# A change to a kernel

A Trainium2 kernel in raw Bass. Each change is traced through the code before it is run; then its result is given, and at the end why.

## The inputs

From the reference program:

~~~python
D_MODEL = 1024
BATCH = 1
SEQ = 512
DEPTH = 1
D_CONV = D_MODEL
CONV_WIDTH = 3
MLA_HEADS = 8
QK_NOPE = 128
QK_ROPE = 64
V_HEAD = 128
Q_LORA = 256
KV_LORA = 128
ROPE_THETA = 10000.0
Q_BLOCK = 128
MEM_LEN = 256
MEM_HEADS = 4
MEM_HEAD_DIM = D_MODEL // MEM_HEADS
N_EXPERTS = 16
EXPERT_FF = 1024
CAPACITY_FACTOR = 2
EPS = 1e-6
IN_COLS = 3 * D_CONV + Q_LORA + KV_LORA + QK_ROPE + 2 * D_MODEL
CHUNK = 64
N_META = 16
POOL_WIDTH = 512
POOL_GROUPS = 4
POOL_GROUP_DIM = POOL_WIDTH // POOL_GROUPS
POOL_WINDOWS = (2, 4, 8, 16)
GLA_HEADS = 4
GLA_DK = 64
GLA_DV = 128
GLA_KEY = GLA_HEADS * GLA_DK
GLA_VAL = GLA_HEADS * GLA_DV
GLA_GATE_RANK = 16
GLA_TAU = 16.0
D_FF = 4 * D_MODEL
IN_SIZES = (POOL_WIDTH, GLA_KEY, GLA_KEY, GLA_VAL, GLA_VAL, GLA_GATE_RANK, D_MODEL, D_MODEL)
N_IN = sum(IN_SIZES)
IN_SPLITS = [int(s) for s in np.cumsum(IN_SIZES)[:-1]]
_drawn_inputs = setup_inputs
def setup_inputs(seed=0):
    out = dict(first_inputs(seed))
    for name, value in second_inputs(seed + 1).items():
        if name != "x":
            out[name + "_2"] = value
    return out
def setup_inputs(seed=0):
    import zlib
    import numpy as np
    out = dict(_drawn_inputs(seed))
    spreads = {}
    factors = {'conv_b': 3.412,
     'q_norm_g': 8.0,
     'kv_norm_g': 8.0,
     'b_gate': 6.712,
     'norm_mem_g': 8.0,
     'norm_memkv_g': 8.0,
     'norm_moe_g': 3.392,
     'b_gate_2': 4.665,
     'gla_norm_2': 4.116}
    for name, (base, spread) in spreads.items():
        noise = np.random.default_rng([zlib.crc32(name.encode()), seed]).standard_normal(out[name].shape)
        drawn = base * np.exp(spread * noise) if base else spread * noise
        out[name] = __import__('jax').numpy.asarray(drawn.astype(out[name].dtype))
    for name, factor in factors.items():
        out[name] = (out[name] * factor).astype(out[name].dtype)
    return out
~~~

## The kernel

This version passes the check below. Parts that the changes do not touch are left out, as marked.

~~~python
from contextlib import ExitStack
import concourse.bass as bass
from concourse import mybir
import numpy as np
F32 = mybir.dt.float32
F32R = mybir.dt.float32r
I32 = mybir.dt.int32
ALU = mybir.AluOpType
ACT = mybir.ActivationFunctionType
AX_X = mybir.AxisListType.X
P = 128
D = 1024
KT = D // P
S = 512
TT = S // P
# ... lines 16 to 25 left out
EXPERTS = 16
CAP = 2 * S // EXPERTS
EPAIRS = EXPERTS // 2
# ... lines 29 to 48 left out
STREAM = [("conv", 12), ("lat", 2), ("glog", 8), ("conv_out", 4), ("mla_out", 4), ("mix_out", 4),
          ("memkv", 8), ("memq", 4), ("mem_out", 4), ("zk", 1), ("zlr", 1),
          ("zq", 1), ("zv", 2), ("za", 2), ("zr", 2), ("zga", 4), ("pool_out", 2), ("zgb", 4),
          ("gla_out", 2), ("w_out", 4), ("ffn", 8 * NFF)]
U0 = {}
_at = 0
for _name, _n in STREAM:
# ... lines 56 to 61 stand in the diff
X_BASE["ffn"] = X_BASE["mix2"] + KT
X_BASE["fin2"] = X_BASE["ffn"] + KT * NFF
NORMS = ["mix1", "mem", "moe", "fin1", "mix2", "ffn", "fin2"]
SPLIT_NORMS = ["mix1", "mem", "mix2", "ffn"]
HN_NORMS = ["mix1", "mem", "moe", "mix2", "ffn"]
Z = {}
for _name in (["k0", "k1", "k2", "k3", "lr0", "lr1", "q0", "q1", "v0", "v1", "vm0", "v2", "v3", "vm1"]
# ... lines 69 to 72 left out
class Marks:
    def __init__(self, sem):
        self.sem, self.count, self.at, self.loop, self.off = sem, 0, {}, None, 0
        self.tile, self.banks = None, {}
    def mark(self, ins, label):
        ins.then_inc(self.sem, 1)
        self.banks[label] = self.tile
        if self.loop is None:
            self.count += 1
            self.at[label] = (self.count, None)
        else:
            self.off += 1
            self.at.setdefault(label, (self.off, self.loop))
# ... lines 86 to 95 left out
def build(nc, t, out):
    with ExitStack() as ctx:
        base = 16512
        arena = ctx.enter_context(nc.sbuf_tensor("arena", [P, 53200], F32))
        def place(name, shape, dtype, offset):
            return nc.alloc_sbuf_tensor_at(name, shape, dtype, offset=offset)
        at = [base]
        def fixed(name, shape, dtype=F32):
            size = int(np.prod(shape[1:])) * 4
            h = place(name, shape, dtype, at[0])
            at[0] += (size + 31) // 32 * 32
            return h
        raw = fixed("raw", [P, RAW, 8 * UC])
        ew_at = at[0]
        w_hi01 = fixed("w_hi01", [P, 2, 8 * UC], F32R)
        w_lo01 = fixed("w_lo01", [P, 2, 8 * UC], F32R)
# ... lines 112 to 118 stand in the diff
        t_at = at[0]
        T = fixed("T", [P, 2, S])
        std_at = at[0]
# ... lines 122 to 130 left out
        gs = fixed("gs", [P, 2, 2])
        std_t = fixed("std_t", [P, TT])
        rstd_t = fixed("rstd_t", [P, TT])
        de = fixed("de", [P, 2, 8])
        R = at[0]
        assert R + 108 * 1024 <= base + 53200 * 4, (R, base + 53200 * 4)
        K = 1024
# ... lines 138 to 176 left out
        TK_hi = place("TK_hi", [P, TT, D], F32R, R + 32 * K)
        TK_lo = place("TK_lo", [P, TT, D], F32R, R + 48 * K)
        sq_fin1 = place("sq_fin1", [P, 4, S], F32, R + 32 * K)
        HF = place("HF", [P, KT, S], F32, R + 64 * K)
# ... lines 181 to 187 stand in the diff
        aff = place("aff", [P, TT, EXPERTS], F32, R + 106 * K + 768)
# ... lines 189 to 195 stand in the diff
        OT = place("OT", [P, 2, S], F32R, std_at)
        H2_hi = place("H2_hi", [P, KT, TOK], F32R, R)
        H2_lo = place("H2_lo", [P, KT, TOK], F32R, R + KT * TOK * 4)
# ... lines 199 to 203 left out
        def second(name, shape, dtype=F32):
            h = place(name, shape, dtype, b2[0])
            b2[0] += int(np.prod(shape[1:])) * 4
# ... lines 207 to 244 left out
        bank = [ctx.enter_context(nc.psum_tensor(f"bank{i}", [P, S], F32)) for i in range(8)]
        def sem(name):
            return ctx.enter_context(nc.semaphore(name))
# ... lines 248 to 266 left out
        x_ready = sem("x_ready")
# ... lines 268 to 316 left out
        router_in = sem("router_in")
        tk_hi_ready = sem("tk_hi_ready")
        tk_lo_ready = sem("tk_lo_ready")
# ... lines 320 to 326 stand in the diff
        xt_ready = sem("xt_ready")
        ot_ready = sem("ot_ready")
        gs_ready = sem("gs_ready")
# ... lines 330 to 332 left out
        xg_ready = sem("xg_ready")
# ... lines 334 to 375 left out
        marks = Marks(pe_done)
# ... lines 377 to 391 left out
            return ew_c[:, s - 10, :] if s < 14 else ew_d[:, s - 14, :]
        def gate_banks(p):
# ... lines 394 to 399 stand in the diff
            return ap.rearrange("p (k n) -> p k n", k=k)
        @block.tensor
        def _(pe):
            mark = marks.mark
            pending = [None] * NB
            n_tile = [0]
            def tile(free):
                b = n_tile[0] % NB
                n_tile[0] += 1
                if pending[b] is not None:
                    pe.wait_ge(*pending[b])
                pending[b] = free
                marks.tile = bank[b]
                return bank[b]
# ... lines 414 to 418 left out
            def mm3(o, lhs, rhs, first, last):
                pe.matmul(o, lhs[0], rhs[0], start=first, stop=False)
                pe.matmul(o, lhs[0], rhs[1], start=False, stop=False)
                return pe.matmul(o, lhs[1], rhs[0], start=False, stop=last)
            def unit(u, kt=8):
                pe.wait_ge(w_lo_ready, u + 1)
                return [dense(w_slot(u, h), kt) for h in (True, False)]
# ... lines 426 to 446 left out
            H = [H_hi, H_lo]
# ... lines 448 to 582 left out
            for h in range(MHEADS):
                if h + 1 < MHEADS:
                    mem_scores(h + 1)
                for j in range(2):
                    o = tile((mpt_1 if j else mpt_0, h + 1))
                    for i in range(TT):
                        pe.wait_ge(mp_ready, 4 * h + i + 1)
                        ins = pe.transpose(o[:, i * P:(i + 1) * P], mp[:, h % 2, i, j * P:(j + 1) * P], ident[:, :])
                    mark(ins, ("mpt", h, j))
                for i in range(2):
                    o = tile((mo_lo_ready, 2 * h + i + 1))
                    for j in range(2):
                        pe.wait_ge(mpt_1 if j else mpt_0, h + 1)
# ... lines 596 to 602 stand in the diff
                    for tt in range(TT):
# ... lines 604 to 650 stand in the diff
                    for tt in range(TT):
                        for part in (TK_hi, TK_lo):
# ... lines 653 to 670 stand in the diff
                                           SG[:, q * 256 + j:(q + 1) * 256:2], ident[:, :])
                    mark(ins, ("xg", p, half))
            def expert_step(p, w, q, lhs, acc):
# ... lines 674 to 693 left out
            def scatter(p, ms):
                for m in ms:
# ... lines 696 to 698 left out
                    if m >= 4:
                        pe.wait_ge(x_ready, 8 * p + 16 + m - 4 + 1)
                    o = bank[4 + m % 4]
                    marks.tile = o
# ... lines 703 to 706 left out
            pe.wait_ge(tk_hi_ready, 8)
            pe.wait_ge(tk_lo_ready, 8)
            pe.wait_ge(pos_ready, 1)
# ... lines 710 to 719 stand in the diff
                for q in range(4):
                    expert_step(p, 1, q, XG, up_banks(p))
                if p:
# ... lines 723 to 730 left out
                if p + 1 < EPAIRS:
# ... lines 732 to 771 left out
            for c in range(2):
                u = U0["zv"] + c
                w = unit(u)
                for j in range(2):
                    o = tile((z_copied, Z[f"v{2 * c + j}"]))
                    for i in range(2):
                        tt = 2 * j + i
# ... lines 779 to 820 left out
            for j in range(2):
                o = tile((kdt_ready, j + 1))
                for a in range(2):
                    tt = 2 * j + a
# ... lines 825 to 894 left out
        def done(eng, label, it=0):
            eng.wait_ge(pe_done, marks.value(label, it))
            return marks.banks.get(label)
        @block.scalar
        def _(act):
# ... lines 900 to 906 left out
            def squares(name, ms=range(KT)):
                n = NORMS.index(name)
                for m in ms:
                    if m >= 4:
                        act.wait_ge(acc_ready, 6 * n + m - 3)
                    if name == "mix1":
                        act.wait_ge(x_in[m // 2], 16)
                    else:
                        act.wait_ge(x_ready, X_BASE[name] + m + 1)
                    act.activation(sq_of(name)[:, (m - 1) % 3 + 1 if m else 0, :], X[:, m, :], ACT.Square).then_inc(sq_ready, 1)
# ... lines 917 to 919 left out
            def his(name, ms=range(KT), dst=H_hi):
                n = HN_NORMS.index(name)
                for m in ms:
                    act.wait_ge(hn_ready, 8 * n + m + 1)
                    act.activation(dst[:, m, :], T[:, m % 2, :], ACT.Copy).then_inc(h_hi_ready, 1)
# ... lines 925 to 935 left out
            act.activation(meta_hi[:, :, :], meta[:, :, :], ACT.Copy).then_inc(meta_hi_ready, 1)
            for i in range(4):
                u = U0["conv"] + 3 * i
                for m in (2 * i, 2 * i + 1):
# ... lines 940 to 942 left out
                    act.activation(V[:, m % 2, 1:S + 1], o[:, :], ACT.Copy).then_inc(xc_copied, 1)
                split_hi(u + 2)
                split_hi(u + 3)
                for m in (2 * i, 2 * i + 1):
                    act.wait_ge(conv_c_ready, m + 1)
                    act.activation(C_hi[:, m, :], T[:, m % 2, :], ACT.Copy).then_inc(c_hi_ready, 1)
                split_hi(u + 4)
            for m, dst in enumerate([cqn[:, 0, :], cqn[:, 1, :], ckvn[:, :], kr[:, :]]):
# ... lines 951 to 953 left out
                act.activation(dst, o[:, :], ACT.Copy).then_inc(lat_copied, 1)
# ... lines 955 to 957 left out
            for m, src in enumerate([cqn[:, 0, :], cqn[:, 1, :], ckvn[:, :]]):
                act.activation(sq[:, m, :], src, ACT.Square).then_inc(lat_sq_ready, 1)
# ... lines 960 to 976 left out
            def heads(it):
                def copy(label, dst, s):
                    o = done(act, label, it)
                    src = o if label != "qrope" else bank[5]
                    act.activation(dst, src[:, :], ACT.Copy).then_inc(s, 1)
# ... lines 982 to 1007 left out
            for i in range(4):
                for m in (2 * i, 2 * i + 1):
                    act.wait_ge(m_ready, m + 1)
                    act.activation(H_hi[:, m, :], G1[:, m, :], ACT.Copy).then_inc(m_hi_ready, 1)
# ... lines 1012 to 1016 left out
            for i in range(4):
                for k in (2 * i, 2 * i + 1):
                    act.wait_ge(mem_n_ready, k + 1)
                    act.activation(MM_hi[:, k, :], memx[:, k, :], ACT.Copy).then_inc(mem_hi_ready, 1)
                split_hi(U0["mix_out"] + i + 2)
            squares("mem")
            for i in range(8):
                for j in range(2):
# ... lines 1025 to 1030 left out
                    act.activation(dst, o[:, 0:UC], ACT.Copy).then_inc(mkv_ready, 1)
# ... lines 1032 to 1037 left out
            for i in range(4):
                for m in (2 * i, 2 * i + 1):
                    o = done(act, ("mq", m))
                    act.activation(mq[:, m, :], o[:, :], ACT.Copy).then_inc(mq_ready, 1)
                split_hi(U0["memq"] + i + 2)
            def mem_exps(h):
                for i in range(TT):
# ... lines 1045 to 1048 left out
                    o = marks.banks[("msc", h, i // 2)]
# ... lines 1050 to 1053 left out
            for h in range(MHEADS):
# ... lines 1055 to 1057 left out
                act.activation(mpt[:, 0, :], o[:, :], ACT.Copy).then_inc(mpt_0, 1)
                for i in range(2):
                    o = done(act, ("mpv", h, i))
# ... lines 1061 to 1078 stand in the diff
                    done(act, ("gather", p, half))
                    act.activation(SG[:, half * S:(half + 1) * S], bank[4 + half][:, :], ACT.Copy,
                                   scale=gs[:, p % 2, 1:2]).then_inc(xt_ready, 1)
            def featured(p):
                for half in range(2):
                    done(act, ("xg", p, half))
                    act.activation(XG[:, 4 * half:4 * half + 4, :],
                                   bank[4 + half][:, :].rearrange("p (a b) -> p a b", a=4), ACT.Copy).then_inc(xg_ready, 1)
            gathered(0)
            featured(0)
            for p in range(EPAIRS):
# ... lines 1090 to 1092 left out
                for half in range(2):
                    done(act, ("at", p, half))
                    act.activation(AT[:, 4 * half:4 * half + 4, :],
                                   up_banks(p)[half][:, :].rearrange("p (a b) -> p a b", a=4), ACT.Copy).then_inc(at_ready, 1)
# ... lines 1097 to 1102 left out
                for half in range(2):
                    act.activation(YO_hi[:, half * S:(half + 1) * S], gate_banks(p)[half][:, :], ACT.Copy,
                                   scale=gs[:, p % 2, 0:1]).then_inc(yo_hi_ready, 1)
            squares("fin1")
            root("fin1")
            act.activation(H2_hi[:, :, 0:META], meta_hi[:, :, :].bitcast(F32), ACT.Copy).then_inc(meta2_ready, 1)
            act.wait_ge(meta_lo_ready, 1)
            act.activation(H2_lo[:, :, 0:META], meta_lo[:, :, :].bitcast(F32), ACT.Copy).then_inc(meta2_ready, 1)
# ... lines 1111 to 1153 left out
            for g in range(4):
                o = done(act, ("pmix", g))
                act.activation(PH_hi[:, g, :], o[:, :], ACT.Copy, scale=vec("pool_scale_2", g)).then_inc(ph_hi_ready, 1)
# ... lines 1157 to 1168 left out
            def gates_b(i):
                for m in (2 * i, 2 * i + 1):
                    z_copy(("zgb", m), f"gb{m}", GB[:, m, :], func=ACT.Sigmoid)
                    if i >= 2:
                        h = m - 4
                        act.wait_ge(og_n_ready, h + 1)
                        act.activation(OG_hi[:, h, :], OG[:, h, :], ACT.Copy).then_inc(og_hi_ready, 1)
# ... lines 1176 to 1194 left out
            for i in range(2):
                for m in range(4 * i, 4 * i + 4):
                    act.wait_ge(y2_ready, m + 1)
                    act.activation(H_hi[:, m, :], GA[:, m, :], ACT.Copy).then_inc(y2_hi_ready, 1)
# ... lines 1199 to 1206 left out
            def hidden(it, last):
                u0 = U0["ffn"]
                for i in range(8):
                    if i < 4:
# ... lines 1211 to 1215 left out
                        for m in (2 * i, 2 * i + 1):
                            act.wait_ge(ff_ready, 8 * it + (m + 1))
                            act.activation(FF_hi[:, m, :], T[:, m % 2, :], ACT.Copy).then_inc(ff_hi_ready, 1)
                    if not (last and i + 2 >= 8):
# ... lines 1220 to 1222 left out
                        act.activation(w_slot(u, True), raw[:, u % RAW, :], ACT.Copy).then_inc(w_hi_ready, 1)
# ... lines 1224 to 1229 left out
        def _(dve):
            steps = [0]
            def link(ins):
                steps[0] += 1
                ins.then_inc(dve_step, 1)
                dve.wait_ge(dve_step, steps[0])
            def rest(dst, src, hi_part):
                return dve.tensor_tensor(out=dst, in0=src, in1=hi_part.bitcast(F32), op=ALU.subtract)
# ... lines 1238 to 1240 left out
            def accumulate(name, ms=range(1, KT - 1)):
                n = NORMS.index(name)
                for m in ms:
                    dve.wait_ge(sq_ready, 8 * n + m + 1)
                    if m > 1:
                        dve.wait_ge(acc_ready, 6 * n + m - 1)
                    s = sq_of(name)
                    dve.tensor_tensor(out=s[:, 0, :], in0=s[:, 0, :], in1=s[:, (m - 1) % 3 + 1, :],
                                      op=ALU.add).then_inc(acc_ready, 1)
# ... lines 1250 to 1286 left out
            rest(meta_lo[:, :, :], meta[:, :, :], meta_hi[:, :, :]).then_inc(meta_lo_ready, 1)
            dve.wait_ge(edges_set, 1)
            for i in range(4):
                u = U0["conv"] + 3 * i
                split_lo(u + 2)
                for m in (2 * i, 2 * i + 1):
# ... lines 1293 to 1303 left out
                    dve.scalar_tensor_tensor(out=y, in0=v[:, 2:S + 2], scalar=vec("conv_w", 16 + m), in1=y,
                                             op0=ALU.mult, op1=ALU.add).then_inc(conv_y_ready, 1)
# ... lines 1306 to 1312 left out
                for m in (2 * i, 2 * i + 1):
                    dve.wait_ge(c_hi_ready, m + 1)
                    rest(C_lo[:, m, :], T[:, m % 2, :], C_hi[:, m, :]).then_inc(c_lo_ready, 1)
# ... lines 1316 to 1333 left out
            dve.tensor_tensor(out=kr[:, :], in0=T[:, 0, :], in1=T[:, 1, :], op=ALU.add).then_inc(lat_ready, 1)
# ... lines 1335 to 1342 left out
            def heads(it):
# ... lines 1344 to 1365 left out
                def values(h):
# ... lines 1367 to 1371 left out
                    rest(C_lo[:, 2 * it + h, :], o[:, :], C_hi[:, 2 * it + h, :]).then_inc(o_lo_ready, 1)
# ... lines 1373 to 1378 left out
                dve.tensor_tensor(out=qrr[:, :], in0=T[:, 0, :], in1=T[:, 1, :], op=ALU.add).then_inc(qrr_ready, 1)
# ... lines 1380 to 1387 left out
            for i in range(4):
# ... lines 1389 to 1393 left out
                for m in (2 * i, 2 * i + 1):
                    dve.wait_ge(m_hi_ready, m + 1)
                    rest(H_lo[:, m, :], G1[:, m, :], H_hi[:, m, :]).then_inc(m_lo_ready, 1)
# ... lines 1397 to 1402 left out
            for i in range(4):
                for k in (2 * i, 2 * i + 1):
                    dve.wait_ge(mem_hi_ready, k + 1)
                    rest(MM_lo[:, k, :], memx[:, k, :], MM_hi[:, k, :]).then_inc(mem_lo_ready, 1)
                for m in (2 * i, 2 * i + 1):
                    o = done(dve, ("mix_out", m))
                    dve.tensor_tensor(out=X[:, m, :], in0=o[:, :], in1=X[:, m, :], op=ALU.add).then_inc(x_ready, 1)
                split_lo(U0["mix_out"] + i + 2)
            accumulate("mem")
            dve.wait_ge(x_ready, KT)
# ... lines 1413 to 1420 left out
            def mem_softmax(h):
                for j in range(2):
                    s = (4 * h + 2 * j) % 8
                    o = done(dve, ("msc", h, j))
                    link(dve.reduce_max(mx[:, s:s + 2], o[:, :].rearrange("p (a b) -> p a b", a=2), AX_X))
                    dve.tensor_scalar(nb[:, s:s + 2], mx[:, s:s + 2], -(MEM ** -0.5), None, ALU.mult)\
                       .then_inc(mnb_ready, 1)
                for i in range(TT):
                    s = (4 * h + i) % 8
                    dve.wait_ge(mexp_done, 4 * h + i + 1)
# ... lines 1431 to 1436 stand in the diff
                    mem_softmax(h + 1)
                o = done(dve, ("mpt", h, 1))
                dve.tensor_copy(mpt[:, 1, :], o[:, :]).then_inc(mpt_1, 1)
                for i in range(2):
                    dve.wait_ge(mo_hi_ready, 2 * h + i + 1)
                    o = marks.banks[("mpv", h, i)]
# ... lines 1443 to 1462 stand in the diff
            lg = aff[:, :, :]
            link(dve.tensor_tensor(out=lg, in0=o[:, 0:TT * EXPERTS].rearrange("p (a b) -> p a b", a=TT),
                                   in1=rstd_t[:, :].unsqueeze(2).broadcast_to([P, TT, EXPERTS]), op=ALU.mult))
# ... lines 1466 to 1494 stand in the diff
                    done(dve, ("ot", p - 1))
                dve.tensor_tensor(out=OH[:, :, :].rearrange("p t (e s) -> p t e s", e=2),
                                  in0=slot_ids[:, :].unsqueeze(1).unsqueeze(1).broadcast_to([P, TT, 2, CAP]),
                                  in1=pos[:, :, 2 * p:2 * p + 2].unsqueeze(3).broadcast_to([P, TT, 2, CAP]),
                                  op=ALU.is_equal).then_inc(oh_ready, 1)
            def routed(p):
                done(dve, ("gs", p))
                for e in range(2):
                    r = slice(e * CAP, (e + 1) * CAP)
                    dve.tensor_copy(gs[r, p % 2, 0:1], bank[6][r, e:e + 1]).then_inc(gs_ready, 1)
                dve.tensor_copy(gs[:, p % 2, 1:2], bank[6][:, 2:3]).then_inc(gs_ready, 1)
                done(dve, ("ot", p))
                dve.tensor_copy(OT[:, p % 2, :], bank[7][:, :]).then_inc(ot_ready, 1)
            def residual(p, last):
                for m in range(KT):
                    o = done(dve, ("scatter", p, m))
# ... lines 1511 to 1521 stand in the diff
                    one_hot(p + 1)
                dve.wait_ge(sg_ready, 2 * p + 2)
# ... lines 1524 to 1529 left out
                if p + 1 < EPAIRS:
# ... lines 1531 to 1538 left out
            dve.wait_ge(x_ready, X_BASE["fin1"] + KT)
# ... lines 1540 to 1546 left out
            dve.wait_ge(x_ready, X_BASE["mix2"] + KT)
# ... lines 1548 to 1553 left out
            for i in range(2):
                o = done(dve, ("z", i))
                dve.tensor_scalar(ZB[:, i, META:TOK], o[:, :], vec("b_gate_2", i), None, ALU.add).then_inc(zb_ready, 1)
# ... lines 1557 to 1660 left out
            for c in range(-1, 7):
# ... lines 1662 to 1664 left out
                for hp in range(2):
                    for e in range(2):
# ... lines 1667 to 1670 left out
                        else:
                            dve.scalar_tensor_tensor(out=ST[hp][r, c + 1, :], in0=ST[hp][r, c, :],
                                                     scalar=de[r, hp, c:c + 1], in1=u,
                                                     op0=ALU.mult, op1=ALU.add).then_inc(st_ready, 1)
            for h in range(4):
# ... lines 1676 to 1681 left out
                if h:
                    dve.wait_ge(og_hi_ready, h)
                    rest(OG_lo[:, h - 1, :], OG[:, h - 1, :], OG_hi[:, h - 1, :]).then_inc(og_lo_ready, 1)
# ... lines 1685 to 1687 left out
            rest(OG_lo[:, 3, :], OG[:, 3, :], OG_hi[:, 3, :]).then_inc(og_lo_ready, 1)
            split_lo(U0["gla_out"] + 1)
            for i in range(2):
                for m in range(4 * i, 4 * i + 4):
# ... lines 1692 to 1697 left out
                    rest(H_lo[:, m, :], GA[:, m, :], H_hi[:, m, :]).then_inc(y2_lo_ready, 1)
                split_lo(U0["gla_out"] + i + 2)
            k = SPLIT_NORMS.index("ffn")
            for i in range(4):
                for m in (2 * i, 2 * i + 1):
                    o = done(dve, ("w_out", m))
                    dve.tensor_tensor(out=X[:, m, :], in0=o[:, :], in1=X[:, m, :], op=ALU.add).then_inc(x_ready, 1)
                    if m >= 2:
                        dve.wait_ge(h_lo_ready, 8 * k + m - 1)
                    dve.wait_ge(x_ready, X_BASE["ffn"] + m + 1)
# ... lines 1708 to 1712 left out
                for m in (2 * i, 2 * i + 1):
                    dve.wait_ge(h_hi_ready, 8 * k + m + 1)
                    rest(C_lo[:, m, :], T[:, m % 2, :], C_hi[:, m, :]).then_inc(h_lo_ready, 1)
# ... lines 1716 to 1718 left out
            def hidden(it, last):
                u0 = U0["ffn"]
                for i in range(8):
                    if i < 4:
# ... lines 1723 to 1726 left out
                        for m in (2 * i, 2 * i + 1):
                            dve.wait_ge(ff_hi_ready, 8 * it + (m + 1))
                            rest(FF_lo[:, m, :], T[:, m % 2, :], FF_hi[:, m, :]).then_inc(ff_lo_ready, 1)
                    else:
                        for j in range(2):
# ... lines 1732 to 1736 left out
                            dve.tensor_tensor(out=X[:, m, :], in0=ffo[:, j, :], in1=X[:, m, :], op=ALU.add)\
                               .then_inc(x_ready, 1)
                            if last and m >= 4:
                                accumulate("fin2", (1, 2, 3) if m == 4 else (m - 1,))
                    if not (last and i + 2 >= 8):
                        u = u0 + i + 2
                        dve.wait_ge(w_hi_ready, 8 * it + (u + 1))
                        rest(w_slot(u, False), raw[:, u % RAW, :], w_slot(u, True)).then_inc(w_lo_ready, 1)
# ... lines 1745 to 1747 left out
            dve.wait_ge(x_ready, X_BASE["fin2"] + KT)
# ... lines 1749 to 1752 left out
        def _(sp):
            for dst, src in ((vecs, t["vecs"]), (meta, t["meta"])):
                sp.dma_start(full(dst), src).then_inc(consts_in, 16)
# ... lines 1756 to 1760 left out
            def load(u, src, kt=KT):
                if U0["zk"] <= u < U0["zk"] + RAW:
                    done(sp, ("mu", EPAIRS - 1, 1, 1 if u % RAW < 2 else 2))
                elif u >= RAW:
                    sp.wait_ge(w_lo_ready, u - RAW + 1)
                sp.dma_start(dense(raw[:, u % RAW, :], kt), src).then_inc(raw_in[u % RAW], 16)
# ... lines 1767 to 1770 left out
            for i in range(4):
# ... lines 1772 to 1774 left out
                if i == 0:
                    for dst, src in ((ident, t["ident"]), (rot_c, t["rot"]), (cos_t, t["cos"]), (sin_t, t["sin"])):
                        sp.dma_start(full(dst), src).then_inc(rope_in, 16)
# ... lines 1778 to 1780 left out
            sp.wait_ge(w_lo_ready, u - RAW + 1)
            slot = dense(raw[:, u % RAW, :])
            sp.dma_start(slot[:, :, 192:256], columns(w_in, c + 384, 64)).then_inc(kr_dup_in, 16)
            sp.dma_start(slot[:, :, 0:192], columns(w_in, c + 256, 192)).then_inc(raw_in[u % RAW], 16)
            matrix("glog", w_in, 8, c + 448)
            def stage(it):
                b = 2 * (NOPE + VH)
                src = t["w_uq"].rearrange("o (k p) (a h c) -> p (o k) a h c", p=P, h=2, c=QKH)
                for c0, c1, d0 in ((0, NOPE, 0), (NOPE, QKH, 2 * NOPE)):
                    for k in range(2):
                        sp.dma_start(uq_w[:, k, d0:d0 + 2 * (c1 - c0)].rearrange("p (h c) -> p h c", h=2),
                                     src[:, k, it, :, c0:c1]).then_inc(stage_in, 16)
                sp.dma_start(ukv_w[:, :], t["w_ukv"].rearrange("o p n -> p (o n)")
                             [:, it * b:(it + 1) * b]).then_inc(stage_in, 16)
            matrix("conv_out", t["w_conv_out"], 4)
            done(sp, ("glog", 15))
            stage(0)
            matrix("mla_out", t["w_mla_out"], 4)
            for it in range(1, PAIRS):
                done(sp, ("v", 1), it - 1)
                stage(it)
            done(sp, ("pv", 1), PAIRS - 1)
# ... lines 1803 to 1808 stand in the diff
            matrix("mem_out", t["w_mem_out"], 4)
            experts = [t[n].rearrange("o e (q p j) f -> (o e) q p (j f)", q=4, p=P, j=2)
                       for n in ("w_exp_gate", "w_exp_up", "w_exp_down")]
            for g in range(EPAIRS * EUNITS):
                p, w, q, e = g // EUNITS, g % EUNITS // 8, g % 8 // 2, g % 2
                if g >= ESLOTS:
                    b = g - ESLOTS
                    done(sp, ("mu", b // EUNITS, b % EUNITS // 8, b % 8 // 2))
                elif g < 2:
                    done(sp, ("mla_out", KT - 1))
                elif g < 2 + RAW:
                    sp.wait_ge(w_lo_ready, U0["zk"])
# ... lines 1821 to 1827 stand in the diff
            matrix("zk", z, 1, zcol["zk"])
            matrix("zlr", z, 1, zcol["zlr"])
            done(sp, ("scatter", EPAIRS - 1, KT - 1))
            sp.wait_ge(x_ready, X_BASE["fin1"] + KT)
            for dst, src in ((reset, t["reset"]), (gate_up, t["w_gate_up_2"].rearrange("o k n -> (o k) n")),
                             (pmix, t["w_pool_mix_2"].rearrange("o g c e -> c (o g) e"))):
                sp.dma_start(full(dst), src).then_inc(b2_in, 16)
            done(sp, ("ss", NORMS.index("mix2"), KT - 1))
            sp.dma_start(full(lmask), t["lmask"]).then_inc(lmask_in, 16)
# ... lines 1837 to 1848 left out
            def hidden_loads(it):
# ... lines 1850 to 1852 left out
                for i in range(8):
                    c = (i % 4) * UC
                    sp.wait_ge(w_lo_ready, 8 * it + (u0 + i - RAW + 1))
# ... lines 1856 to 1860 left out
            for m in range(KT):
                sp.wait_ge(out_ready, m + 1)
                sp.dma_start(out_v[:, m, :], X[:, m, :]).then_inc(stored, 16)
            sp.wait_ge(stored, 16 * KT)
def constants():
    c = {"ident": np.eye(P, dtype=np.float32)}
    c["slot_ids"] = np.tile(np.arange(1, CAP + 1, dtype=np.float32), (P, 1))
    half = ROPE // 2
    rot = np.zeros((P, P), np.float32)
    for b in range(0, P, ROPE):
        for i in range(half):
# ... lines 1872 to 1877 stand in the diff
    reset = np.ones(TOK, np.float32)
    reset[0] = 0.0
    reset[META::CHUNK] = 0.0
    c["reset"] = np.tile(reset, (P, 1))
    i = np.arange(P)
    m = np.zeros((P, LEVELS + 1, P), np.float32)
# ... lines 1884 to 1887 left out
    m[:, LEVELS, :] = np.eye(P, dtype=np.float32)
# ... lines 1889 to 1917 left out
~~~

## The check

Each version is built for the chip and then run in the instruction-level simulator with its race detector on. The run must end, and the outputs must be finite and agree with the reference within bounds. A version can fail by a data race, a semaphore race, a deadlock, NaN or inf, wrong values, a read of memory that it has not written, or a refusal by the build. The simulator fills memory that was never written with NaN and refuses most reads of bytes that still belong to an earlier tile. The race detector takes semaphore waits and drains, with what follows from them, as order. Queue order serves between TensorE's matmuls and transposes, except in the row-tile case below; on another engine it does not order a compute instruction's write after an earlier compute instruction's read, whatever the distance. It also counts as data races, when nothing orders them, two engines on one PSUM bank and 32-partition quadrant, reads included; two matmuls from different row tiles of one tiling mode into one bank and quadrant; and two Pool instructions in which different Q7 cores both read or both write the same 16 partitions, the cores being counted from each operand's start partition. A wait on an engine's compute instruction covers its earlier compute instructions. Most reads of SBUF or PSUM bytes last written under another tensor's name are refused, padding included.

## Change 1, to the kernel above

~~~diff
--- before.py
+++ after.py
@@ -56,6 +56,7 @@
     U0[_name] = _at
     _at += _n
 EUNITS = 24
+BUSY = 44
 ESLOTS = 16
 X_BASE = {"mem": 0, "moe": KT, "fin1": KT + KT * EPAIRS}
 X_BASE["mix2"] = X_BASE["fin1"] + KT
@@ -112,7 +113,9 @@
         X = fixed("X", [P, KT, S])
         ident = fixed("ident", [P, P])
         ones = fixed("ones", [P, P])
+        rot_at = at[0]
         rot_c = fixed("rot_c", [P, P])
+        tri = place("tri", [P, P], F32, rot_at)
         vecs = fixed("vecs", [P, NVEC + 2])
         sq_at = at[0]
         sq = fixed("sq", [P, 4, S])
@@ -181,7 +184,7 @@
         XG = place("XG", [P, KT, P], F32, R + 96 * K)
         AT = place("AT", [P, KT, P], F32, R + 100 * K)
         aff_t = place("aff_t", [EXPERTS, S], F32, R + 100 * K)
-        mask = place("mask", [EXPERTS, S], F32, R + 102 * K)
+        picked = place("picked", [P, TT, EXPERTS], F32, R + 102 * K)
         OH = place("OH", [P, TT, P], F32R, R + 104 * K)
         w_router = place("w_router", [P, KT, EXPERTS], F32, R + 106 * K)
         slot_ids = place("slot_ids", [P, CAP], F32, R + 106 * K + 512)
@@ -189,7 +192,6 @@
         pos = place("pos", [P, TT, EXPERTS + 2], F32, R + 107 * K)
         m8 = place("m8", [EXPERTS, 8], F32, R + 107 * K + 288)
         affr = place("affr", [P, TT, EPAIRS, 3], F32, R + 107 * K + 320)
-        lin1 = place("lin1", [EXPERTS, S], F32, t_at)
         SG = place("SG", [P, D], F32, t_at)
         YO_hi = place("YO_hi", [P, D], F32R, sq_at)
         YO_lo = place("YO_lo", [P, D], F32R, sq_at + 4 * K)
@@ -320,7 +322,8 @@
         logit_ready = sem("logit_ready")
         logit_exp = sem("logit_exp")
         aff_ready = sem("aff_ready")
-        pos_t_ready = sem("pos_t_ready")
+        left_ready = sem("left_ready")
+        picked_ready = sem("picked_ready")
         pos_ready = sem("pos_ready")
         oh_ready = sem("oh_ready")
         affr_ready = sem("affr_ready")
@@ -394,6 +397,13 @@
             return bank[0:2] if p % 2 == 0 else bank[2:4]
         def up_banks(p):
             return bank[2:4] if p % 2 == 0 else bank[0:2]
+        def tk_part(h, n):
+            if n < 4:
+                return h[:, n, 0:S]
+            tt, c = 2 * (n % 2), S + 256 * (n // 2 - 2)
+            return h[:, tt:tt + 2, c:c + 256]
+        def tk_view(o, n):
+            return o[:, :] if n < 4 else o[:, :].rearrange("p (a b) -> p a b", a=2)
         def sq_of(name):
             return sq_fin1 if name == "fin1" else sq
         def dense(ap, k=8):
@@ -596,7 +606,7 @@
                         c = h * MEM + i * P
                         ins = pe.matmul(o[:, :], mv[:, j, c:c + P], mpt[:, j, :], start=(j == 0), stop=(j == 1))
                     mark(ins, ("mpv", h, i))
-            pe.wait_ge(router_in, 32)
+            pe.wait_ge(router_in, 48)
             def logits(ks):
                 for k in ks:
                     pe.wait_ge(hn_ready, 16 + k + 1)
@@ -604,47 +614,81 @@
                         ins = pe.matmul(bank[5][:, tt * EXPERTS:(tt + 1) * EXPERTS], HF[:, k, tt * P:(tt + 1) * P],
                                         w_router[:, k, :], start=(k == 0 and tt == 0), stop=(k == KT - 1 and tt == TT - 1))
                 return ins
-            def token_major(dh):
+            def token_major(k0, n, at):
+                per = 4 // n
+                for j in range(TT // per):
+                    o = tile((tk_lo_ready, at + j + 1))
+                    for i in range(4):
+                        tt = per * j + i // n
+                        ins = pe.transpose(o[:, i * P:(i + 1) * P], HF[:, k0 + i % n, tt * P:(tt + 1) * P], ident[:, :])
+                    mark(ins, ("tk", at + j))
+            n = NORMS.index("moe")
+            def token_sums(j):
                 for tt in range(TT):
-                    o = tile((tk_lo_ready, TT * dh + tt + 1))
-                    for i in range(4):
-                        ins = pe.transpose(o[:, i * P:(i + 1) * P], HF[:, 4 * dh + i, tt * P:(tt + 1) * P], ident[:, :])
-                    mark(ins, ("tk", tt, dh))
-            for i in range(4):
+                    ins = pe.matmul(bank[4][:, tt:tt + 1], sq[:, j, tt * P:(tt + 1) * P], ones[:, 0:1],
+                                    start=(j == 0 and tt == 0), stop=(j == 1 and tt == TT - 1))
+                return ins
+            for i in range(3):
                 dense_tiles(U0["mem_out"] + i, "mem_out", 2 * i, S, H, lambda m: (x_ready, 8 + m + 1),
                             ready=(mo_lo_ready, 0))
                 if i:
                     logits((2 * i - 2, 2 * i - 1))
-                if i == 3:
-                    token_major(0)
-            marks.tile = bank[5]
-            mark(logits((6, 7)), "logits")
-            n = NORMS.index("moe")
+            token_major(0, 4, 0)
+            w = unit(U0["mem_out"] + 3)
+            for i in range(2):
+                o = tile((x_ready, 8 + 6 + i + 1))
+                for k in range(KT):
+                    ins = mm3(o[:, :], [x[:, k, i * P:(i + 1) * P] for x in w], [x[:, k, :] for x in H], k == 0, k == KT - 1)
+                mark(ins, ("mem_out", 6 + i))
+                if i == 0:
+                    logits((4, 5))
+                    token_major(4, 2, 4)
+            marks.at[("unit", U0["mem_out"] + 3)] = marks.at[("mem_out", 7)]
+            logits((6,))
             pe.wait_ge(std_ready, n)
             pe.wait_ge(acc_ready, 6 * n + 6)
+            token_sums(0)
+            marks.tile = bank[5]
+            mark(logits((7,)), "logits")
             pe.wait_ge(sq_ready, 8 * n + KT)
-            for tt in range(TT):
-                for j in range(2):
-                    ins = pe.matmul(bank[4][:, tt:tt + 1], sq[:, j, tt * P:(tt + 1) * P], ones[:, 0:1],
-                                    start=(j == 0), stop=(j == 1))
-            mark(ins, ("ss", n, KT - 1))
-            marks.banks[("ss", n, KT - 1)] = bank[4]
-            token_major(1)
+            marks.tile = bank[4]
+            mark(token_sums(1), ("ss", n, KT - 1))
+            token_major(6, 2, 6)
             pe.wait_ge(aff_ready, 1)
             marks.tile = bank[6]
             for tt in range(TT):
                 ins = pe.transpose(bank[6][0:EXPERTS, tt * P:(tt + 1) * P], aff[:, tt, :], ident[:, :])
             mark(ins, "aff_t")
-            pe.wait_ge(pos_t_ready, 2)
+            pe.wait_ge(tk_hi_ready, 4)
+            for i in range(BUSY):
+                pe.matmul(bank[5][:, :], TK_hi[:, i % TT, 0:P], TK_hi[:, i % TT, 0:S], start=True, stop=True)
+            pe.wait_ge(left_ready, 1)
             marks.tile = bank[7]
             for tt in range(TT):
                 ins = pe.transpose(bank[7][:, tt * EXPERTS:(tt + 1) * EXPERTS], aff_t[:, tt * P:(tt + 1) * P],
                                    ident[0:EXPERTS, 0:EXPERTS])
+            mark(ins, "left")
+            pe.wait_ge(picked_ready, 1)
+            marks.tile = bank[6]
+            pe.matmul(bank[6][:, 0:TT * EXPERTS], tri[:, :], picked[:, :, :].rearrange("p a b -> p (a b)"),
+                      start=True, stop=False)
+            for s in range(1, TT):
+                ins = pe.matmul(bank[6][:, s * EXPERTS:TT * EXPERTS], ones[:, :],
+                                picked[:, 0:TT - s, :].rearrange("p a b -> p (a b)"), start=False, stop=(s == TT - 1))
             mark(ins, "pos")
             flush()
+            def scales(p):
+                pe.wait_ge(affr_ready, 1)
+                if p >= 2:
+                    pe.wait_ge(x_ready, 8 * (p - 2) + 16 + KT)
+                for tt in range(TT):
+                    ins = pe.matmul(bank[6][:, 0:3], OH[:, tt, :].bitcast(F32), affr[:, tt, p, :],
+                                    start=(tt == 0), stop=(tt == TT - 1))
+                mark(ins, ("gs", p))
             def route(p):
                 pe.wait_ge(oh_ready, p + 1)
-                pe.wait_ge(affr_ready, 1)
+                if p == 0:
+                    scales(p)
                 for half in range(2):
                     if p >= 2:
                         pe.wait_ge(x_ready, 8 * (p - 2) + 16 + 4 + half + 1)
@@ -653,18 +697,14 @@
                             ins = pe.matmul(bank[4 + half][:, :], OH[:, tt, :], part[:, tt, half * S:(half + 1) * S],
                                             start=(tt == 0 and part is TK_hi), stop=(tt == TT - 1 and part is TK_lo))
                     mark(ins, ("gather", p, half))
-                if p >= 2:
-                    pe.wait_ge(x_ready, 8 * (p - 2) + 16 + KT)
-                for tt in range(TT):
-                    ins = pe.matmul(bank[6][:, 0:3], OH[:, tt, :].bitcast(F32), affr[:, tt, p, :],
-                                    start=(tt == 0), stop=(tt == TT - 1))
-                mark(ins, ("gs", p))
+                if p:
+                    scales(p)
                 for tt in range(TT):
                     ins = pe.transpose(bank[7][:, tt * P:(tt + 1) * P], OH[:, tt, :].bitcast(F32), ident[:, :])
                 mark(ins, ("ot", p))
             def feature_turn(p):
-                pe.wait_ge(xt_ready, 2 * p + 2)
                 for half in range(2):
+                    pe.wait_ge(xt_ready, 2 * p + half + 1)
                     for i in range(4):
                         q, j = 2 * half + i // 2, i % 2
                         ins = pe.transpose(bank[4 + half][:, i * P:(i + 1) * P],
@@ -710,10 +750,10 @@
             route(0)
             feature_turn(0)
             for p in range(EPAIRS):
-                pe.wait_ge(xg_ready, 2 * p + 2)
                 if p:
                     pe.wait_ge(at_ready, 2 * p)
                 for q in range(4):
+                    pe.wait_ge(xg_ready, 2 * p + q // 2 + 1)
                     expert_step(p, 0, q, XG, gate_banks(p))
                 if p:
                     pe.wait_ge(yo_lo_ready, 2 * p)
@@ -1061,18 +1101,20 @@
                     act.activation(H_hi[:, 2 * h + i, :], o[:, :], ACT.Copy).then_inc(mo_hi_ready, 1)
             for i in range(2):
                 split_hi(U0["mem_out"] + i + 2)
-            def token_major(dh, tts=range(TT)):
-                for tt in tts:
-                    o = done(act, ("tk", tt, dh))
-                    act.activation(TK_hi[:, tt, dh * S:(dh + 1) * S], o[:, :], ACT.Copy).then_inc(tk_hi_ready, 1)
-            squares("moe")
-            token_major(0)
+            def token_major(ns):
+                for n in ns:
+                    o = done(act, ("tk", n))
+                    act.activation(tk_part(TK_hi, n), tk_view(o, n), ACT.Copy).then_inc(tk_hi_ready, 1)
+            squares("moe", range(6))
+            token_major(range(4))
+            squares("moe", (6,))
+            token_major((4, 5))
+            squares("moe", (7,))
             done(act, ("ss", NORMS.index("moe"), KT - 1))
             act.activation(std_t[:, :], bank[4][:, 0:TT], ACT.Sqrt, bias=eps, scale=1.0 / D).then_inc(std_ready, 1)
-            token_major(1, (0, 1))
             act.wait_ge(logit_ready, 1)
             act.activation(aff[:, :, :], aff[:, :, :], ACT.Exp).then_inc(logit_exp, 1)
-            token_major(1, (2, 3))
+            token_major((6, 7))
             def gathered(p):
                 act.wait_ge(gs_ready, 3 * p + 3)
                 for half in range(2):
@@ -1431,6 +1473,11 @@
                     link(dve.reciprocal(ri[:, s:s + 1], sm[:, s:s + 1]))
                     dve.tensor_scalar(mp[:, h % 2, i, :], mp[:, h % 2, i, :], ri[:, s:s + 1], None,
                                       ALU.mult).then_inc(mp_ready, 1)
+            def token_lo(ns):
+                for n in ns:
+                    dve.wait_ge(tk_hi_ready, n + 1)
+                    o = marks.banks[("tk", n)]
+                    rest(tk_part(TK_lo, n), tk_view(o, n), tk_part(TK_hi, n)).then_inc(tk_lo_ready, 1)
             mem_softmax(0)
             for h in range(MHEADS):
                 if h + 1 < MHEADS:
@@ -1443,20 +1490,20 @@
                     rest(H_lo[:, 2 * h + i, :], o[:, :], H_hi[:, 2 * h + i, :]).then_inc(mo_lo_ready, 1)
             for i in range(4):
                 for m in (2 * i, 2 * i + 1):
+                    if m == 6:
+                        token_lo((0, 1, 2, 3))
+                    if m == 7:
+                        accumulate("moe", (6,))
+                        token_lo((4, 5))
                     o = done(dve, ("mem_out", m))
                     dve.tensor_tensor(out=X[:, m, :], in0=o[:, :], in1=X[:, m, :], op=ALU.add).then_inc(x_ready, 1)
                     dve.wait_ge(x_ready, KT + m + 1)
                     dve.tensor_scalar(HF[:, m, :], X[:, m, :], vec("norm_moe_g", m), None, ALU.mult).then_inc(hn_ready, 1)
-                    if m >= 2:
+                    if 2 <= m < 7:
                         accumulate("moe", (m - 1,))
                 if i < 2:
                     split_lo(U0["mem_out"] + i + 2)
-            def token_lo(dh, tts=range(TT)):
-                for tt in tts:
-                    dve.wait_ge(tk_hi_ready, TT * dh + tt + 1)
-                    o = marks.banks[("tk", tt, dh)]
-                    rest(TK_lo[:, tt, dh * S:(dh + 1) * S], o[:, :], TK_hi[:, tt, dh * S:(dh + 1) * S]).then_inc(tk_lo_ready, 1)
-            token_lo(0)
+            link(dve.memset(pos[:, :, :], 0.0))
             dve.wait_ge(std_ready, NORMS.index("moe") + 1)
             link(dve.reciprocal(rstd_t[:, :], std_t[:, :]))
             o = done(dve, "logits")
@@ -1466,29 +1513,34 @@
             link(dve.reduce_max(mx[:, 0:TT], lg, AX_X))
             dve.tensor_tensor(out=aff[:, :, :], in0=lg, in1=mx[:, 0:TT].unsqueeze(2).broadcast_to([P, TT, EXPERTS]),
                               op=ALU.subtract).then_inc(logit_ready, 1)
-            token_lo(1, (0, 1))
             dve.wait_ge(logit_exp, 1)
             link(dve.reduce_sum(sm[:, 0:TT], aff[:, :, :], AX_X))
             link(dve.reciprocal(ri[:, 0:TT], sm[:, 0:TT]))
             dve.tensor_tensor(out=aff[:, :, :], in0=aff[:, :, :],
                               in1=ri[:, 0:TT].unsqueeze(2).broadcast_to([P, TT, EXPERTS]), op=ALU.mult)\
                .then_inc(aff_ready, 1)
-            dve.memset(lin1[:, :], 1.0)
-            token_lo(1, (2,))
-            link(dve.memset(pos[:, :, :], 0.0))
-            o = done(dve, "aff_t")
-            dve.tensor_copy(aff_t[:, :], o[0:EXPERTS, :]).then_inc(pos_t_ready, 1)
-            dve.wait_ge(pos_t_ready, 1)
-            for _ in range(CAP // 8):
-                link(dve.max(out=m8[:, :], in_=aff_t[:, :]))
-                link(dve.match_replace(out=aff_t[:, :], in_to_replace=m8[:, :], in_values=aff_t[:, :], imm_value=-1.0))
-            link(dve.tensor_scalar(mask[:, :], aff_t[:, :], 0.0, None, ALU.is_lt))
-            link(dve.tensor_tensor_scan(aff_t[:, :], lin1[:, :], mask[:, :], 0.0, ALU.mult, ALU.add))
-            dve.tensor_tensor(out=aff_t[:, :], in0=aff_t[:, :], in1=mask[:, :], op=ALU.mult).then_inc(pos_t_ready, 1)
-            token_lo(1, (3,))
+            dve.wait_ge(router_in, 48)
+            dve.wait_ge(aff_ready, 1)
+            link(dve.tensor_copy(affr[:, :, :, 0:2], aff[:, :, :].rearrange("p t (a b) -> p t a b", b=2)))
+            dve.tensor_copy(affr[:, :, :, 2:3], rstd_t[:, :].unsqueeze(2).unsqueeze(3).broadcast_to([P, TT, EPAIRS, 1]))\
+               .then_inc(affr_ready, 1)
+            token_lo((6,))
+            left = done(dve, "aff_t")[0:EXPERTS, :]
+            for i in range(CAP // 8):
+                link(dve.max(out=m8[:, :], in_=left))
+                ins = dve.match_replace(out=aff_t[:, :], in_to_replace=m8[:, :], in_values=left, imm_value=-1.0)
+                left = aff_t[:, :]
+                if i + 1 < CAP // 8:
+                    link(ins)
+            ins.then_inc(left_ready, 1)
+            token_lo((7,))
+            o = done(dve, "left")
+            dve.tensor_scalar(picked[:, :, :], o[:, 0:TT * EXPERTS].rearrange("p (a b) -> p a b", a=TT), 0.0, None,
+                              ALU.is_lt).then_inc(picked_ready, 1)
+            dve.wait_ge(picked_ready, 1)
             o = done(dve, "pos")
-            dve.tensor_copy(pos[:, :, 0:EXPERTS], o[:, 0:TT * EXPERTS].rearrange("p (a b) -> p a b", a=TT))\
-               .then_inc(pos_ready, 1)
+            dve.tensor_tensor(out=pos[:, :, 0:EXPERTS], in0=o[:, 0:TT * EXPERTS].rearrange("p (a b) -> p a b", a=TT),
+                              in1=picked[:, :, :], op=ALU.mult).then_inc(pos_ready, 1)
             dve.wait_ge(pos_ready, 1)
             def one_hot(p):
                 if p:
@@ -1511,11 +1563,7 @@
                     dve.tensor_tensor(out=X[:, m, :], in0=o[:, :], in1=X[:, m, :], op=ALU.add).then_inc(x_ready, 1)
                     if last and m >= 2:
                         accumulate("fin1", (m - 1,))
-            dve.wait_ge(router_in, 32)
             one_hot(0)
-            link(dve.tensor_copy(affr[:, :, :, 0:2], aff[:, :, :].rearrange("p t (a b) -> p t a b", b=2)))
-            dve.tensor_copy(affr[:, :, :, 2:3], rstd_t[:, :].unsqueeze(2).unsqueeze(3).broadcast_to([P, TT, EPAIRS, 1]))\
-               .then_inc(affr_ready, 1)
             routed(0)
             for p in range(EPAIRS):
                 if p + 1 < EPAIRS:
@@ -1803,6 +1851,7 @@
             sp.dma_start(memx[:, :, :], t["memT"].rearrange("(k p) s -> p k s", p=P)).then_inc(mem_in, 16)
             sp.dma_start(w_router[:, :, :], t["w_router"]).then_inc(router_in, 16)
             sp.dma_start(slot_ids[:, :], t["slot_ids"]).then_inc(router_in, 16)
+            sp.dma_start(tri[:, :], t["tri"]).then_inc(router_in, 16)
             matrix("mix_out", t["w_mix_out"], 4)
             matrix("memkv", t["w_mem_kv"], 8)
             matrix("memq", t["w_mem_q"], 4)
@@ -1821,7 +1870,7 @@
                 elif g < 14:
                     done(sp, ("mem_out", KT - 1))
                 else:
-                    done(sp, ("tk", TT - 1, 1))
+                    done(sp, ("tk", 7))
                 sp.dma_start(expert_slot(g), experts[w][2 * p + e, q]).then_inc(ew_in[g % ESLOTS], 16)
             z = t["w_in_2"]
             zcol = {"zk": 768, "zlr": 2048, "zq": 512, "zv": 1024, "za": 0, "zr": 1536}
@@ -1872,6 +1921,7 @@
             rot[b + half + i, b + i] = -1.0
             rot[b + i, b + half + i] = 1.0
     c["rot"] = rot
+    c["tri"] = np.triu(np.ones((P, P), np.float32))
     inv = (1.0 / (np.float32(10000.0) ** (np.arange(0, ROPE, 2, dtype=np.float32) / np.float32(ROPE)))).astype(np.float32)
     ang = np.arange(S, dtype=np.float32)[None, :] * np.tile(inv, P // half)[:, None]
     c["cos"], c["sin"] = np.cos(ang).astype(np.float32), np.sin(ang).astype(np.float32)
~~~

### Trace

1. Hunks in order.
 - BUSY = 44.
 - `tri` is placed at `rot_at`, over `rot_c`.
 - `mask` gives way to `picked` [128,4,16] at R+102K, and `lin1` is removed.
 - `pos_t_ready` gives way to `left_ready` and `picked_ready`.
 - Helpers `tk_part` and `tk_view` are added.
 - PE: router wait 48; mem_out unit 3 unrolled; eight "tk" tiles in a new order; `token_sums` in bank 4; BUSY matmuls in bank 5; "left" in bank 7; "pos" by matmuls in bank 6; `scales` moved for p = 0; finer `xt_ready` and `xg_ready` waits.
 - ACT: `squares`/`token_major` reordered.
 - DVE: `token_lo`, `accumulate`, `affr` and the selection reordered.
 - SP: `tri` load, and the ("tk", 7) wait. Host: `tri` = triu.

2. `tri` over `rot_c`. Could rotary matmuls still read those bytes? The load follows `done(sp, ("pv", 1), PAIRS - 1)` on SP, a mark on PE after the last pair's rotary work. PE waits `router_in, 48`, all three DMAs, so no partial count is trusted. `tri` is written under its own name. Nothing printed reads `rot_c` afterwards. Closed.

3. Token-major indices.
 - `token_major(0,4,0)`: per = 1, tile j holds chunks 0..3 of tt = j. `tk_part` for n<4 is `h[:, n, 0:S]`.
 - `token_major(4,2,4)`: per = 2. Tile 4 holds tt 0,0,1,1 with chunks 4,5,4,5. `tk_part(4)` gives tt = 0, c = 512, so `h[:,0:2,512:768]`. Tile 5 gives tt = 2, c = 512.
 - Tiles 6 and 7 give c = 768 with tt 0 and 2, chunks 6 and 7.
 - The view (a b) with b = 256 matches. All of [4,1024] is covered once.

4. Do the interleaved waits deadlock? NB is in omitted lines. Banks 4 and 5 hold sums and logits while tiles rotate, which fits four rotating banks. Tiles run m4 m5 t0 t1 t2 t3 m6 t4 t5 m7 t6 t7.
 - t0..t3 wait on X updates m2..m5, done before DVE reaches m = 6.
 - ACT does `squares` 0..5. m = 5 needs acc 6n+2, given at DVE m = 3. It then copies tk 0..3. DVE at m = 6 does `token_lo((0,1,2,3))`, needing tk_hi 1..4. m6 on PE waits tk_lo 1, then DVE finishes m = 6 with `accumulate` 5 (sq 8n+6, available).
 - t4 and t5 need tk_lo 2 and 3 and `HF` 4,5, covered by `logits((4, 5))`. ACT does square 6, needing acc 6n+3 and x of m = 6, then copies tk 4,5. Neither needs mem_out 7.
 - DVE at m = 7 takes `accumulate("moe", (6,))`, sq 8n+7, then `token_lo((4, 5))`, then waits for mem_out 7. PE's tile for that needs tk_lo 4. It closes.
 - t6 waits for X 6, t7 for tk_lo 5; both are earlier. `tk_lo_ready` and `tk_hi_ready` total 8.

5. Square slots. Square 6 writes slot 3, last read by `accumulate` 3 (acc 6n+3). Square 7 writes slot 1, last read by `accumulate` 4, covered by 6n+4. `token_sums(0)` waits acc 6n+6 and reads slot 0; `token_sums(1)` waits sq 8n+8 and reads slot 1. Does the split group survive one start? Only (j 0, tt 0) starts, clearing the bits of bank 4 in all quadrants. Columns 1..3 then overwrite on clear bits, and j = 1 adds to all four. The Trainium skill's PSUM page gives exactly that rule. `std_ready, n` frees the bank from the previous norm.

6. Unrolled mem_out unit 3. `w = unit(...)` waits its low part, which DVE splits at i = 1. m6 and m7 take columns 0:128 and 128:256, with full k. `H` was fully waited by unit 0's tiles, since every output sums all k. Free counts 8+7 and 8+8 match `x_ready`.
 Is `TK_hi` now written while mem_out 6,7 still read H? The H addresses are omitted. Expert slots 10..13 wait for mem_out 7 and slots 14,15 for the last "tk". `TK_hi` and `TK_lo` occupy R+32K to R+64K and `HF` R+64K to R+80K. `H2_hi` shows that R is reusable from 0. Four 8 KiB slots fit R..R+32K and two fit `HF`'s 16 KiB; that reading puts H below `TK_hi`. No printed line contradicts it, and none proves it.

7. Are `HF` and expert slots still safe? The last reader of `HF` is tk 7, after `logits((7,))`, and SP waits `("tk", 7)`. Slots 10..13 wait mem_out 7, still marked. The "unit" label is set by hand to mem_out 7's position, a correct completion point.

8. BUSY matmuls. They write bank 5 after `aff_ready`, and DVE read the logits before producing `aff`, so the read is ordered first. Operands are `TK_hi` columns 0:512, written at tk_hi 4. ACT's remaining copies write columns 768 on. Types are F32R on both sides, output 512 columns, one bank. The later gather into bank 5 is on PE and starts anew.

9. Selection.
 - `dve.max` and `match_replace` first read bank 6 [0:16]; `m8` and `aff_t` are in SBUF, so only one tensor input is in PSUM. Each step is linked except the last, which raises `left_ready`.
 - CAP = 64 gives 8 rounds. -1 marks survive the fp32 transpose into bank 7, and softmax values are not negative.
 - `picked` is 1/0 on [128,4,16]. PE writes bank 6 only after `picked_ready`, beyond every DVE read of it.

10. Positions. triu gives out[m] = sum over k ≤ m, an inclusive prefix. For s = 1, columns 16:64 get blocks 0..2; s = 2, 32:64 get 0..1; s = 3, 48:64 get 0. Block 3 thus gets blocks 2, 1, 0. The start clears only at the first matmul. `pos` = rank × `picked`, matching `slot_ids` 1..64. One input is PSUM, one SBUF. `picked` shares bytes with `AT`, first written after `pos_ready`, OH and the expert steps, so both readers are finished.

11. `affr` and `pos` moves. `pos` is memset with a link before the multiply; its two extra columns stay zero. `affr` reads `aff` behind `aff_ready` and `rstd_t` behind its link. Byte ranges: `pos` ends 107K+288, `m8` +320, `affr` +704. No overlap.

12. Route. `scales(0)` writes bank 6 after `oh_ready` 1, hence after DVE read "pos". For later p the order is unchanged. Half 0 of `feature_turn` reads SG columns 0..511, written at xt 2p+1, the same event that ends ACT's read of bank 4; half 1 likewise with bank 5. XG chunks 2q and 2q+1 lie in half q//2, so 2p+q//2+1 is enough if `expert_step` uses those chunks. Its body is omitted, but the layout 4·half + 2·(q%2) + j is 2q + j.

13. Forecast: no fault appears in order, values or legality. The riskiest new access is the early write of `TK_hi` before the last mem_out matmuls; the slot waits of step 7 imply that H lies elsewhere. The riskiest visible one is BUSY on bank 5, closed by `pe.wait_ge(aff_ready, 1)`. A pass is expected.

Verdict before the run: it passes the check (chance of passing: 87 in 100).

### Result

The version passed the check. It also gave the right result on a Trainium2 chip.

## Why change 1 passed

A near version deadlocked:

~~~text
DeadlockException: Deadlock detected!
simulate(): machine quiescent with 45 timeline(s) still parked — deadlock:
  core 0 I-10037: parked on SemWait { wait: SyncWait { sync_type: semaphore, id: 131, ant_name: Some("pe_done"), wait_mode: sem_ge_imm, wait_value: Some(238), wait_reg: None }, receive_overhead_ns: 7 }
  core 0 I-11352: parked on SemWait { wait: SyncWait { sync_type: semaphore, id: 131, ant_name: Some("pe_done"), wait_mode: sem_ge_imm, wait_value: Some(241), wait_reg: None }, receive_overhead_ns: 0 }
[cut]
~~~

From that version to this one:

~~~diff
--- before.py
+++ after.py
@@ -1491,6 +1491,7 @@
             for i in range(4):
                 for m in (2 * i, 2 * i + 1):
+                    if m == 6:
+                        token_lo((0, 1, 2, 3))
                     if m == 7:
-                        token_lo((0, 1, 2, 3))
                         accumulate("moe", (6,))
                         token_lo((4, 5))
~~~

The tightest point is the order on DVE around `("mem_out", 6)`. PE transposes tk 0 to 3 before that tile, and with four rotating banks its `tile(...)` call waits for `tk_lo_ready` 1. Only `token_lo` on DVE raises that semaphore, so it must run before DVE waits for mem_out 6. The line `if m == 6: token_lo((0, 1, 2, 3))` does this. ACT can feed it: `squares("moe", range(6))` needs nothing later than X 5, and the four tk_hi copies follow.

The near version held the same call back to `m == 7`. DVE then waited for mem_out 6, PE for `tk_lo_ready`, and neither could move. The two printed values fit: from mem_out 6 to mem_out 7 the marks are tk 4, tk 5, mem_out 7, three steps, as from 238 to 241. So 238 is likely DVE's wait for mem_out 6, and 241 likely SP's `done(sp, ("mem_out", KT - 1))` ahead of the expert loads. The message does not name the engines.

The rule comes from the code: `tile` makes PE wait in program order on the count stored for the bank. NB is not printed. Four fits the fixed use of banks 4 to 7.

The trace in hindsight. The forecast was right. Step 4 decided it: it lists the tiles m4 m5 t0 t1 t2 t3 m6 t4 t5 m7 t6 t7 and closes m6 on `tk_lo_ready` 1, given by `token_lo` at m = 6. Recounted, its other waits hold too: t4 on 2, t5 on 3, m7 on 4, t6 on X 6, t7 on 5. Step 4 took four rotating banks by inference, step 6 took the place of H and the slot layout from left-out lines, and step 12 assumed the body of `expert_step`. Step 13 ranked the `TK_hi` overlap and BUSY as riskiest and passed over the wait that the near version breaks. The pass settles the doubt about H and XG for the simulated run, and the chip result was right as well.

To carry over. When tiles of a second kind are put between matmul tiles on rotating banks, list the tiles in PE order with each free count, and check that the engine giving that count does so before it waits for the later tile.
